# A change to a kernel

A Trainium2 kernel in raw Bass for eight cores. Each change is traced through the code before it is run; then its result is given, and at the end why.

## The reference

~~~python
import jax
import jax.numpy as jnp
from jax import lax
import numpy as np
D_MODEL = 1024
BATCH = 2
SEQ = 8192
DEPTH = 1
CHUNK = 64
LEFT_CHUNKS = 8
N_HEADS = 8
HEAD_DIM = 64
ATTN_WIDTH = N_HEADS * HEAD_DIM
POOL_WINDOWS = (2, 4, 8, 16)
POOL_GROUPS = len(POOL_WINDOWS)
POOL_WIDTH = 512
POOL_GROUP_DIM = POOL_WIDTH // POOL_GROUPS
REL_CLIP = 128
D_FF = 2816
N_BRANCHES = 2
IN_COLS = 3 * ATTN_WIDTH + POOL_WIDTH + N_BRANCHES * D_MODEL
N_ADA = 9
EPS = 1e-6
kernel_name = 'hybrid_chunk_attn_pool_block'
def rms_norm(x, g):
    xf = x.astype(jnp.float32)
    y = xf * lax.rsqrt(jnp.mean(xf * xf, axis=-1, keepdims=True) + EPS)
    return (y * g.astype(jnp.float32)).astype(x.dtype)
def modulate(h, shift, scale):
    return h * (1 + scale) + shift
def swiglu(h, w_in, w_out):
    a, b = jnp.split(h @ w_in, 2, axis=-1)
    return (jax.nn.silu(a) * b) @ w_out
def chunk_band_attention(q, k, v, q_gain, k_gain, rel_bias):
    b, s, _ = q.shape
    nc = s // CHUNK
    band = (LEFT_CHUNKS + 1) * CHUNK
    q = rms_norm(q.reshape(b, nc, CHUNK, N_HEADS, HEAD_DIM), q_gain)
    k = rms_norm(k.reshape(b, nc, CHUNK, N_HEADS, HEAD_DIM), k_gain)
    v = v.reshape(b, nc, CHUNK, N_HEADS, HEAD_DIM)
    pad = ((0, 0), (LEFT_CHUNKS, 0), (0, 0), (0, 0), (0, 0))
    kp = jnp.pad(k, pad)
    vp = jnp.pad(v, pad)
    kb = jnp.concatenate([kp[:, w:w + nc] for w in range(LEFT_CHUNKS + 1)], axis=2)
    vb = jnp.concatenate([vp[:, w:w + nc] for w in range(LEFT_CHUNKS + 1)], axis=2)
    scores = jnp.einsum('bnqhd,bnkhd->bnhqk', q, kb).astype(jnp.float32) * (HEAD_DIM ** -0.5)
    r = np.arange(CHUNK)
    j = np.arange(band)
    dist = (LEFT_CHUNKS - j // CHUNK)[None, :] * CHUNK + r[:, None] - (j % CHUNK)[None, :]
    idx = np.clip(dist, -REL_CLIP, REL_CLIP) + REL_CLIP
    bias = rel_bias[:, idx].astype(jnp.float32)
    key_chunk = np.arange(nc)[:, None] - LEFT_CHUNKS + (j // CHUNK)[None, :]
    valid = jnp.asarray(key_chunk >= 0)[None, :, None, None, :]
    scores = jnp.where(valid, scores + bias[None, None], -1e30)
    p = jax.nn.softmax(scores, axis=-1).astype(v.dtype)
    out = jnp.einsum('bnhqk,bnkhd->bnqhd', p, vb)
    return out.reshape(b, s, ATTN_WIDTH)
def multiscale_pool(u, w_group, scale):
    b, s, _ = u.shape
    ug = u.reshape(b, s, POOL_GROUPS, POOL_GROUP_DIM).astype(jnp.float32)
    cs = jnp.pad(jnp.cumsum(ug, axis=1), ((0, 0), (1, 0), (0, 0), (0, 0)))
    t = np.arange(s)[:, None]
    win = np.array(POOL_WINDOWS)[None, :]
    start = np.maximum(t + 1 - win, 0)
    count = (t + 1 - start).astype(np.float32)
    lo = cs[:, start, np.arange(POOL_GROUPS)[None, :], :]
    mean = (cs[:, 1:] - lo) / count[None, :, :, None]
    mixed = (mean - ug).astype(u.dtype)
    y = jnp.einsum('bsgc,gcd->bsgd', mixed, w_group).reshape(b, s, POOL_WIDTH)
    return y * scale
def token_mix(h, w_in, q_gain, k_gain, rel_bias, w_attn_out, w_pool_group, pool_scale, w_pool_out, w_o):
    z = h @ w_in
    a3 = 3 * ATTN_WIDTH
    q, k, v, u, ga, gb = jnp.split(
        z, [ATTN_WIDTH, 2 * ATTN_WIDTH, a3, a3 + POOL_WIDTH, a3 + POOL_WIDTH + D_MODEL], axis=-1)
    ya = chunk_band_attention(q, k, v, q_gain, k_gain, rel_bias) @ w_attn_out
    yb = multiscale_pool(u, w_pool_group, pool_scale) @ w_pool_out
    merged = jax.nn.sigmoid(ga) * ya + jax.nn.sigmoid(gb) * yb
    return merged @ w_o
def setup_inputs(seed: int = 0) -> dict:
    key = jax.random.key(seed)
    ks = jax.random.split(key, 24)
    f32 = jnp.float32
    L = DEPTH
    def nrm(k, shape, scale):
        return jax.random.normal(k, shape, f32) * scale
    def gain(k, shape):
        return 1.0 + 0.05 * jax.random.normal(k, shape, f32)
    return {
        'x': nrm(ks[0], (BATCH, SEQ, D_MODEL), 1.0),
        'c': nrm(ks[1], (BATCH, D_MODEL), 1.0),
        'w_ada': nrm(ks[2], (L, D_MODEL, N_ADA * D_MODEL), D_MODEL ** -0.5),
        'b_ada': nrm(ks[3], (L, N_ADA * D_MODEL), 0.02),
        'g_ffn1': gain(ks[4], (L, D_MODEL)),
        'w_ffn1_in': nrm(ks[5], (L, D_MODEL, 2 * D_FF), D_MODEL ** -0.5),
        'w_ffn1_out': nrm(ks[6], (L, D_FF, D_MODEL), D_FF ** -0.5),
        'g_mix': gain(ks[7], (L, D_MODEL)),
        'w_in': nrm(ks[8], (L, D_MODEL, IN_COLS), D_MODEL ** -0.5),
        'q_gain': gain(ks[9], (L, HEAD_DIM)),
        'k_gain': gain(ks[10], (L, HEAD_DIM)),
        'rel_bias': nrm(ks[11], (L, N_HEADS, 2 * REL_CLIP + 1), 0.5),
        'w_attn_out': nrm(ks[12], (L, ATTN_WIDTH, D_MODEL), ATTN_WIDTH ** -0.5),
        'w_pool_group': nrm(ks[13], (L, POOL_GROUPS, POOL_GROUP_DIM, POOL_GROUP_DIM), POOL_GROUP_DIM ** -0.5),
        'pool_scale': gain(ks[14], (L, POOL_WIDTH)),
        'w_pool_out': nrm(ks[15], (L, POOL_WIDTH, D_MODEL), POOL_WIDTH ** -0.5),
        'w_o': nrm(ks[16], (L, D_MODEL, D_MODEL), D_MODEL ** -0.5),
        'g_ffn2': gain(ks[17], (L, D_MODEL)),
        'w_ffn2_in': nrm(ks[18], (L, D_MODEL, 2 * D_FF), D_MODEL ** -0.5),
        'w_ffn2_out': nrm(ks[19], (L, D_FF, D_MODEL), D_FF ** -0.5),
    }
def reference(x, c, w_ada, b_ada, g_ffn1, w_ffn1_in, w_ffn1_out, g_mix, w_in, q_gain, k_gain,
              rel_bias, w_attn_out, w_pool_group, pool_scale, w_pool_out, w_o, g_ffn2,
              w_ffn2_in, w_ffn2_out):
    b = x.shape[0]
    cc = jax.nn.silu(c)
    for l in range(DEPTH):
        mod = (cc @ w_ada[l] + b_ada[l]).reshape(b, N_ADA, D_MODEL)
        sh1, sc1, gt1, sh2, sc2, gt2, sh3, sc3, gt3 = [mod[:, i, None, :] for i in range(N_ADA)]
        h = modulate(rms_norm(x, g_ffn1[l]), sh1, sc1)
        x = x + 0.5 * gt1 * swiglu(h, w_ffn1_in[l], w_ffn1_out[l])
        h = modulate(rms_norm(x, g_mix[l]), sh2, sc2)
        x = x + gt2 * token_mix(h, w_in[l], q_gain[l], k_gain[l], rel_bias[l], w_attn_out[l],
                                w_pool_group[l], pool_scale[l], w_pool_out[l], w_o[l])
        h = modulate(rms_norm(x, g_ffn2[l]), sh3, sc3)
        x = x + 0.5 * gt3 * swiglu(h, w_ffn2_in[l], w_ffn2_out[l])
    return x
~~~

## The kernel

This version passes the check below. Parts that the changes do not touch are left out, as marked.

~~~python
# ... lines 1 to 5 stand in the diff
F32 = mybir.dt.float32
BF16 = mybir.dt.bfloat16
AF = mybir.ActivationFunctionType
ALU = mybir.AluOpType
D = 1024
DFF = 2816
NJ = DFF // 128
TM = 2048
TB = 512
EPS = 1e-6
NCST = 184
HD = 64
VW = HD + 2
NPR = 7
ARENA_BYTES = 212736
def val(x):
    return x.get() if isinstance(x, Lazy) else x
class Bank:
    __slots__ = ("ps", "n", "kind", "base", "fixed", "last", "others", "left", "end", "ahead", "first")
    def __init__(self, ps, n=1, kind="", fixed=None):
        self.ps, self.n, self.kind, self.fixed = ps, n, kind, fixed
        self.base = None
        self.ahead = self.first = None
# ... lines 29 to 32 left out
    def all(self):
        return Lazy(self, lambda a: a, tuple(range(self.n)))
    def one(self, j):
        return Lazy(self, lambda a: a[:, j * 512:(j + 1) * 512], (j,))
    def two(self):
        return self.all().rearrange("p (a b) -> p a b", a=2)
class Lazy:
    __slots__ = ("bank", "f", "js")
    def __init__(self, bank, f, js):
        self.bank, self.f, self.js = bank, f, js
    def get(self):
        b = self.bank
        o = 0 if b.base is None else b.base
        return self.f(b.ps[:, o * 512:(o + b.n) * 512])
    def __getitem__(self, k):
        return Lazy(self.bank, lambda a: self.f(a)[k], self.js)
    def rearrange(self, pat, **kw):
        return Lazy(self.bank, lambda a: self.f(a).rearrange(pat, **kw), self.js)
    @property
    def shape(self):
        return self.get().shape
    @property
    def dtype(self):
# ... lines 56 to 62 stand in the diff
    ENG = ("pe", "act", "dve", "pool", "sp")
    CELL = 64
    def __init__(self):
        self.q = {e: [] for e in self.ENG}
        self.ops = []
        n = ARENA_BYTES // self.CELL + 2
        self.lw = np.full((4, n), -1, np.int64)
        self.lr = {}
        self.ncell = n
# ... lines 72 to 77 stand in the diff
    def _quads(self, ap):
        dt = 2 if ap.dtype == BF16 else 4
        pst = ap.ap[0][0]
        w = ap.tensor.shape[1]
# ... lines 82 to 87 left out
        for s, c in reversed(dims):
# ... lines 89 to 91 left out
            for lo, hi in ivs:
                if s <= hi - lo:
                    nxt.append((lo, hi + s * (c - 1)))
# ... lines 95 to 98 left out
    def op(self, eng, fn, reads=(), writes=(), deps=(), dma=None):
        o = Op()
        o.eng, o.fn, o.dma = eng, fn, dma
        o.marked = dma is not None
        i = len(self.ops)
        o.idx = len(self.q[eng])
        key = eng if dma is None else "D" + dma
        raw = set()
        oth = set()
        for isw, aps in ((False, reads), (True, writes)):
            for ap in aps:
# ... lines 110 to 129 left out
        for isw, aps in ((False, reads), (True, writes)):
# ... lines 131 to 171 left out
    def finalize(self):
        known = {e: {} for e in self.ENG}
        cum = {}
        for o in self.ops:
# ... lines 176 to 180 left out
            for d in sorted(o.deps, key=lambda d: -d.idx):
# ... lines 182 to 188 left out
                for a, b in d.known.items():
                    if a != o.eng and k.get(a, -1) < b:
# ... lines 191 to 193 left out
        for e in self.ENG:
            n = 0
            for o in self.q[e]:
                if o.dma is not None:
                    o.sem = o.dma
# ... lines 199 to 203 left out
                keys.add(o.sem)
        return sorted(keys)
    def emit(self, ename, eng, sems):
        for o in self.q[ename]:
# ... lines 208 to 210 left out
            if o.marked:
                ins.then_inc(sems[o.sem], 16 if o.dma is not None else 1)
    def cells(self, ap):
        _, ivs = self._quads(ap)
        out = set()
        for lo, hi in ivs:
            out.update(range(lo // self.CELL, (hi - 1) // self.CELL + 1))
        return out
    def rec(self, eng, make, reads, writes, cost, deps=(), dma=None, tab=None, size=0):
        r = Rec()
# ... lines 221 to 226 stand in the diff
        for isw, aps in ((False, reads), (True, writes)):
            for ap in aps:
                if isinstance(ap, Lazy):
                    b = ap.bank
                    banks[id(b)] = b
                    if b.first is None:
                        b.first = r
                        if b.ahead is not None:
                            pre.add(b.ahead.first)
                    elif eng == "pe":
                        pre.add(b.first)
                    for j in ap.js:
                        if b.last[j] is not None:
                            pre.add(b.last[j])
                        if isw:
                            pre.update(b.others[j])
                            b.others[j] = []
                            b.last[j] = r
                        else:
                            pre.update(o for o in b.others[j] if o.eng != eng)
                            b.others[j].append(r)
                    continue
                if ap.tensor.name != "arena":
                    continue
                for c in self.cells(ap):
                    w = self.cw.get(c)
                    if w is not None:
                        pre.add(w)
                    if isw:
                        pre.update(self.cr.get(c, ()))
                        self.cr[c] = []
                        self.cw[c] = r
                    else:
                        self.cr.setdefault(c, []).append(r)
        pre.discard(r)
        r.pre = pre
        r.need = len(pre)
        r.ready = 0.0
# ... lines 265 to 267 left out
        for p in pre:
            p.succ.append(r)
        self.recs.append(r)
        self.newest[eng] = r
# ... lines 272 to 280 stand in the diff
            if r.zone == 1:
                left1[r.eng] += 1
            else:
                strict[r.eng][r.zone // 2].append(r)
# ... lines 285 to 295 left out
        def place(b):
            if b.kind in limit:
                if kinds.get(b.kind, 0) >= limit[b.kind] or sum(kinds.values()) >= nonterm:
# ... lines 299 to 312 left out
        def when(r):
            t = r.ready
            for b in r.banks:
                if b.base is None:
# ... lines 317 to 321 left out
        def pick(e):
            f = free[e]
            if strict[e][0] or (not left1[e] and strict[e][1]):
                r = (strict[e][0] or strict[e][1])[0]
                if r.need:
# ... lines 327 to 329 left out
            if not left1[e]:
                return None
            fu, av = future[e], avail[e]
# ... lines 333 to 339 stand in the diff
                t = when(r)
                if t is None:
                    continue
                if t <= f:
                    if e == "act" and r.tab is not None and table[0] is not None and r.tab != table[0]:
# ... lines 345 to 351 stand in the diff
                    best = (t, r)
            if alt is not None:
                return (f, alt)
# ... lines 355 to 361 left out
        def push(r):
            if r.zone == 1:
                f = future[r.eng]
                k = (r.ready, r.idx, r)
# ... lines 366 to 369 left out
        for r in recs:
            if r.need == 0:
                push(r)
        n = len(recs)
        while len(out) < n:
# ... lines 375 to 404 left out
            if r.dma is not None:
                dma_free[0] = max(end, dma_free[0]) + r.size / 300e3
                end = dma_free[0] + 2.0
            r.due = t
            for b in r.banks:
                b.left -= 1
                b.end = max(b.end, end + r.lat)
                if b.left == 0:
                    for j in range(b.n):
                        hold[b.base + j] = None
                        freeat[b.base + j] = b.end
                    if b.kind in limit:
                        kinds[b.kind] -= 1
            for q in r.succ:
                q.need -= 1
                lat = (0.0 if e == q.eng == "pe" else r.lat)
                if q.eng == "pe" and e != "pe":
                    lat += 0.3
                q.ready = max(q.ready, end + lat)
                if q.need == 0:
                    push(q)
            out.append(r)
        return out
    def replay(self):
        for r in self.order():
            r.op = self.op(r.eng, r.make(), [val(x) for x in r.reads], [val(x) for x in r.writes],
                           [d.op for d in r.deps], r.dma)
    @staticmethod
    def nel(ap):
        return int(np.prod(ap.shape[1:]))
    def _dve(self, out, ins, fast):
        n = self.nel(out)
# ... lines 437 to 442 stand in the diff
        if lhsT.shape[0] == 64:
            c = c / 2
        elif 64 < n <= 128:
            c = max(c, 0.055)
        def make():
            o = val(out)
            return lambda e: e.matmul(o, lhsT=lhsT, rhs=rhs, start=start, stop=stop)
        return self.rec("pe", make, [lhsT, rhs], [out], max(c, 0.025), [after])
    def act(self, out, in_, func, scale=1.0, bias=None, after=None):
        r = [in_] + ([bias] if bias is not None else []) + ([scale] if not isinstance(scale, float) else [])
        tab = {AF.Silu: "silu", AF.Exp: "ln", AF.Ln: "ln", AF.Sigmoid: "sig"}.get(func)
        c = 0.18 + self.nel(in_) / 1200.0 + 0.09 * (len(r) - 1)
        def make():
            o, i = val(out), val(in_)
            if bias is None:
                return lambda e: e.activation(out=o, in_=i, func=func, scale=scale)
            return lambda e: e.activation(out=o, in_=i, func=func, bias=bias, scale=scale)
        return self.rec("act", make, r, [out], c, [after], tab=tab)
    def tt(self, out, in0, in1, op, eng="dve"):
        fast = all(x.dtype == BF16 for x in (out, in0, in1))
        def make():
            o, a, b = val(out), val(in0), val(in1)
            return lambda e: e.tensor_tensor(out=o, in0=a, in1=b, op=op)
        return self.rec(eng, make, [in0, in1], [out], self._dve(out, [in0, in1], fast))
    def stt(self, out, in0, scalar, in1, op0, op1, accum=None):
        r = [in0, in1] + ([scalar] if not isinstance(scalar, float) else [])
        def make():
            o, a, b = val(out), val(in0), val(in1)
            if accum is None:
                return lambda e: e.scalar_tensor_tensor(out=o, in0=a, scalar=scalar, in1=b, op0=op0, op1=op1)
            return lambda e: e.scalar_tensor_tensor(out=o, in0=a, scalar=scalar, in1=b, op0=op0, op1=op1, accum_out=accum)
        return self.rec("dve", make, r, [out] + ([accum] if accum is not None else []),
                        self._dve(out, [in0, in1], False) + 0.05)
    def ts(self, out, in0, s1, op0, eng="dve"):
        r = [in0] + ([s1] if not isinstance(s1, float) else [])
        def make():
            o, a = val(out), val(in0)
            return lambda e: e.tensor_scalar(out=o, in0=a, scalar1=s1, scalar2=None, op0=op0)
        c = self._dve(out, [in0], True) + 0.04
        return self.rec(eng, make, r, [out], c if eng == "dve" else 0.9)
    def recip(self, out, in_):
        def make():
            o, i = val(out), val(in_)
            return lambda e: e.reciprocal(out=o, in_=i)
        return self.rec("dve", make, [in_], [out], 0.2)
    def copy(self, out, in_, eng="dve"):
        def make():
            o, i = val(out), val(in_)
            return lambda e: e.tensor_copy(out=o, in_=i)
        return self.rec(eng, make, [in_], [out], self._dve(out, [in_], True))
    def memset(self, out, v, eng="dve"):
        return self.rec(eng, lambda: (lambda e: e.memset(out, v)), [], [out], 0.25)
    def load(self, q, out, in_, sem, deps=()):
        return self.rec(q, lambda: (lambda e: e.dma_start(out=out, in_=in_)), [], [out], 0.7 if q == "pool" else 0.1,
                        deps, sem, size=512 * self.nel(out))
    def store(self, q, out, in_, sem):
        return self.rec(q, lambda: (lambda e: e.dma_start(out=out, in_=in_)), [in_], [], 0.1, (), sem,
                        size=512 * self.nel(in_))
class Side:
    def __init__(self):
        self.q = deque()
    def add(self, ths):
        self.q.extend(ths)
# ... lines 506 to 510 left out
def build_nc():
    nc = bass.Bass("TRN2", target_bir_lowering=False)
    def din(name, shape):
        return nc.dram_tensor(name, list(shape), F32, kind="ExternalInput").ap()
# ... lines 515 to 529 left out
    outT = nc.dram_tensor("outT", [4, 128, 8, TB], F32, kind="ExternalOutput").ap()
    P = Prog()
    arena_cm = nc.sbuf_tensor("arena", [128, ARENA_BYTES // 2], BF16)
    psum_cm = nc.psum_tensor("ps", [128, 4096], F32)
    arena = arena_cm.__enter__()
# ... lines 535 to 541 left out
    def view(o, dt, shape):
        n = int(np.prod(shape))
        if dt == BF16:
            v = arena[:, o // 2: o // 2 + n]
        else:
            v = arena[:, o // 2: o // 2 + 2 * n].bitcast(F32)
        if len(shape) == 2:
            return v.rearrange("p (a b) -> p a b", a=shape[0])
        if len(shape) == 3:
            return v.rearrange("p (a b c) -> p a b c", a=shape[0], b=shape[1])
        return v
    CST = view(alloc(NCST * 4), F32, (NCST,))
    MRAW = view(alloc(288), F32, (72,))
    MOD = view(alloc(288), F32, (72,))
    DER = view(alloc(288), F32, (9, 8))
    ONES = view(alloc(256), BF16, (128,))
    BONES = view(alloc(256), BF16, (128,))
    EPSC = view(alloc(64), F32, (8,))
    NB = view(alloc(64), F32, (8,))
# ... lines 561 to 566 left out
    XB = [view(alloc(16384), F32, (8, TB)) for _ in range(4)]
    o_h = alloc(5 * 8192)
    H = [view(o_h + 8192 * i, BF16, (8, TB)) for i in range(5)]
    SQ = [view(alloc(2048), BF16, (2, TB)) for _ in range(2)]
    RSTD = [view(alloc(2048), F32, (TB,)) for _ in range(2)]
    TMP = [view(alloc(2048), F32, (TB,)) for _ in range(2)]
    base = off[0]
    HALO = view(alloc(16384), F32, (8, TB))
    ACTB = [view(alloc(5120), BF16, (5, TB)) for _ in range(5)]
    WOX = [view(alloc(2048), BF16, (1, D)) for _ in range(2)]
    SA = [view(alloc(1024), BF16, (TB,)) for _ in range(2)]
# ... lines 578 to 591 stand in the diff
    SQK = [view(kvb + 12416, BF16, (2 * TB,))]
    EXPB = view(o_w + 4096 * 8, BF16, (8, 256))
    UB = [view(o_h, F32, (528,)), view(o_w + 4096 * 9, F32, (528,))]
    TT = [view(o_h + 2112, F32, (528,)), view(o_h + 4224, F32, (528,))]
    MIXED = [view(o_h + 6336, BF16, (TB,)), view(o_w + 4096 * 9 + 2112, BF16, (TB,)), view(base - 4096, BF16, (TB,)),
             view(base - 2048, BF16, (TB,))]
    SG = [view(o_h + 4096 * i, F32, (2, TB)) for i in range(2)]
    TABT = view(o_h + 3 * 8192, F32, (8, 256))
    def pring(pas):
        o = o_h + 8192 * (3 if pas == 0 else 1)
        return ([view(o + 2048 * i, BF16, (2, TB)) for i in range(NPR)],
                [view(o + 2048 * NPR + 1024 * i, BF16, (4, 128)) for i in range(2)])
    def piece(i, shape=(2, D)):
        return view(o_w + 4096 * i, BF16, shape)
    heads = {}
    def pbank(n=1, kind="", fixed=None, line=None):
        b = Bank(ps, n, kind, fixed)
        if line is not None:
            b.ahead = heads.get(line)
            heads[line] = b
        return b
    def xk(b, kt):
        return HALO[:, kt, :] if b == 0 else XB[b - 1][:, kt, :]
    def xb(b):
        return HALO if b == 0 else XB[b - 1]
    def ada_load(j, slot, sem):
        return P.load("sp", slot, w_ada[j], sem)
    def ada_dot(j, slot):
        return P.stt(slot, slot, 1.0, CB[:, :], ALU.mult, ALU.mult, accum=MRAW[:, j:j + 1])
    def der(i, kind, lo, hi):
        c = 24 * i + 8 * kind
        P.tt(MOD[:, c + lo:c + hi], MRAW[:, c + lo:c + hi], CST[:, 8 + c + lo:8 + c + hi], ALU.add)
# ... lines 624 to 631 left out
    def norm_parts(b, sub, mode, sqs=None, tmps=None):
# ... lines 633 to 635 left out
        sb = pbank(fixed=6 + i % 2 if i < 2 else None)
        sbk = sb.one(0)
# ... lines 638 to 642 left out
        def sq(p):
            return lambda: P.act(sqs[p % ns][:, :, :], x[:, 2 * p:2 * p + 2, :], AF.Square)
        def st(p):
            def f():
                for q in range(2):
                    P.mm(sbk, ONES[:, :], sqs[p % ns][:, q, :], p == 0 and q == 0, p == 3 and q == 1)
            return f
        def ln():
            P.act(r, sbk, AF.Ln, bias=EPSC[:, 0:1])
            P.act(r, r, AF.Exp, scale=-0.5)
        def ap(kt):
            def f():
                t = tmps[kt % len(tmps)]
                P.stt(t, x[:, kt, :], DER[:, 3 * sub, kt:kt + 1], r, ALU.mult, ALU.mult)
                if mode == "act" or (mode == "mix" and kt % 2 == 0):
                    P.act(h[:, kt, :], t, AF.Identity, bias=DER[:, 3 * sub + 1, kt:kt + 1])
                else:
                    P.ts(h[:, kt, :], t, DER[:, 3 * sub + 1, kt:kt + 1], ALU.add, "dve")
            return f
        stats = [sq(0), sq(1), st(0), sq(2), st(1), sq(3), st(2), st(3), ln]
# ... lines 663 to 672 stand in the diff
    XR = [view(base + 17408, F32, (8, TB)), view(o_w + 4 * 4096, F32, (8, TB))]
    tiles = [w1i[half * NJ + j] for j in range(4) for half in (0, 1)]
    tiles += [w_ada[8 * s_ + k] for k in range(8) for s_ in (1, 0)]
    STAGE = [XB[2 + i // 4][:, 2 * (i % 4):2 * (i % 4) + 2, :].rearrange("p a b -> p (a b)") for i in range(8)]
    slots = STAGE + [RING[i % 6] for i in range(16)]
    tn = [0]
    def tile_load():
        n = tn[0]
        if n < len(tiles):
            tn[0] += 1
            P.load("sp", slots[n], tiles[n], "d_s%d" % n if n < 8 else "d_a%d" % ((n - 8) % 6))
    for b in range(2):
        for p in range(4):
            P.load("sp", xb(b)[:, 2 * p:2 * p + 2, :], xT[b][:, 2 * p:2 * p + 2, :], "d_x%d%d" % (b, p))
# ... lines 687 to 689 left out
    P.memset(BONES[:, :], 0.0)
    P.memset(BONES[0:64, 0:64], 1.0 / 64.0)
    P.memset(BONES[64:128, 64:128], 1.0 / 64.0)
    P.memset(EPSC[:, :], EPS)
    WARM = view(base + 16384, BF16, (TB,))
    P.memset(WARM[:, :], 0.0)
    P.act(CB[:, :], CB[:, :], AF.Silu)
    B1 = view(o_b1, F32, (8,))
    P.stt(B1, CST[:, 16:24], 1.0, CST[:, 80:88], ALU.add, ALU.mult)
    RAW = view(base + 41984, F32, (32, 16))
    SCALE = [RAW[:, 16 + kt, 0:1] for kt in range(8)]
    SHIFT = [RAW[:, 24 + kt, 0:1] for kt in range(8)]
    FIRST = [pbank(2, fixed=2 * j) for j in range(4)]
    def warm(n, bk, start, after=None):
        for _ in range(n):
            P.mm(FIRST[bk // 2].one(bk % 2), WARM[:, 0:128], WARM[:, :], start, start, after)
    for b in range(2):
        st, _ = norm_parts(b, 0, "mix")
# ... lines 708 to 747 left out
    GS = [4, 4, 4, 5, 5]
    G0 = [sum(GS[:g]) for g in range(5)]
    def ffn(w_i, w_o_, sub, blocks, side, wi_slots, wo_odd, wo_even, started=False, tail=None, last=None):
        chunks = [(g, c) for g in range(5) for c in range((GS[g] + 1) // 2)]
        nload = [0]
        def wi_load():
# ... lines 754 to 759 left out
            nt = min(2, G0[g] + GS[g] - j0)
            sa, sb = wi_slots[k % 2]
            for s, o in ((sa, 0), (sb, NJ)):
                P.load("pool", piece(s)[:, 0:nt, :], w_i[o + j0:o + j0 + nt].rearrange("j p c -> p j c"), "d_w%d" % s)
        ucnt = [0]
        def unit(k, jj, b, done=None):
            g, c = chunks[k]
            sa, sb = wi_slots[k % 2]
            jl = 2 * c + jj
            pb = pbank(2, line="ff") if done is None else FIRST[done]
            if done is None:
                for s, o in ((sa, 0), (sb, 1)):
# ... lines 772 to 779 stand in the diff
            nk = min(4, GS[g])
            for i in range(2):
                P.load("pool", piece(sl[i])[:, :, :],
                       w_o_[(G0[g] + 2 * i) * 128:(G0[g] + 2 * i + 2) * 128].rearrange("(j p) c -> p j c", p=128),
                       "d_w%d" % sl[i])
            if GS[g] == 5:
                P.load("pool", WOX[g % 2][:, :, :],
                       w_o_[(G0[g] + 4) * 128:(G0[g] + 5) * 128].rearrange("(j p) c -> p j c", p=128), "d_wx%d" % (g % 2))
        def wo_t(g, jl, n):
            if jl == 4:
                return WOX[g % 2][:, 0, n * 128:(n + 1) * 128]
            sl = wo_odd if g % 2 else wo_even
            return piece(sl[jl // 2])[:, jl % 2, n * 128:(n + 1) * 128]
        def outproj(g, b, n):
# ... lines 794 to 801 stand in the diff
            return wi_load()
        def body():
            if started:
                nload[0] = 2
# ... lines 806 to 822 left out
            for g in range(5):
                if g > 0:
                    wo_load(g)
                    for c in range((GS[g] + 1) // 2):
                        wi_load()
                        for jj in range(min(2, GS[g] - 2 * c)):
# ... lines 829 to 837 left out
                else:
                    if last is not None:
                        last()
# ... lines 841 to 847 stand in the diff
        sq4 = SQ + [view(scr + 2048 * i, BF16, (2, TB)) for i in range(2)]
        tmp4 = TMP + [view(scr + 4096 + 2048 * i, F32, (TB,)) for i in range(2)]
        for b in range(first, last + 1):
            v = 4 * (bi + b - first)
            st, ap = norm_parts(b, sub, "mix", sq4, tmp4)
            for u, f in ((v - 6, st[:2]), (v - 5, st[2:4]), (v - 4, st[4:] + ap[:4]), (v - 3, ap[4:])):
# ... lines 854 to 857 left out
    def g0_norms(v, slots):
        for f in slots.get(v, []):
# ... lines 860 to 874 left out
            ada_step()
    def last_1():
        while ada_j[0] < 72:
# ... lines 878 to 892 stand in the diff
        for p in range(4):
            P.load("sp", XB[b - 1][:, 2 * p:2 * p + 2, :], xT[b][:, 2 * p:2 * p + 2, :], "d_x%d%d" % (b, p))
        if b == 2:
# ... lines 896 to 902 left out
    ready = {}
    def w_src(key):
        kind = key[0]
        if kind == "K":
            return [(slice(0, 2), w_in[4 + 2 * key[1]:6 + 2 * key[1]].rearrange("j p c -> p j c"))]
        if kind == "Q":
            return [(slice(0, 2), w_in[2 * key[1]:2 + 2 * key[1]].rearrange("j p c -> p j c"))]
        if kind == "U":
            return [(slice(0, 2), w_in[12 + 2 * key[1]:14 + 2 * key[1]].rearrange("j p c -> p j c"))]
        if kind == "A":
            return [(slice(0, 2), w_in[16 + 2 * key[1]:18 + 2 * key[1]].rearrange("j p c -> p j c"))]
        if kind == "B":
            return [(slice(0, 2), w_in[24 + 2 * key[1]:26 + 2 * key[1]].rearrange("j p c -> p j c"))]
        if kind == "P":
            return [(slice(0, 2), w_ap[2 * key[1]:2 + 2 * key[1]].rearrange("j p c -> p j c"))]
        if kind == "O":
            return [(slice(0, 2), w_o[2 * key[1]:2 + 2 * key[1]].rearrange("j p c -> p j c"))]
    def pump():
        while wq and free:
            key = wq.popleft()
            i = free.popleft()
            ready[key] = i
            if key[0] == "V":
                P.load("pool", piece(i, (4, TB)), w_v[:, 4 * key[1]:4 * key[1] + 4, :], "d_w%d" % i)
            else:
                P.load("pool", piece(i), w_src(key)[0][1], "d_w%d" % i)
    def release(*keys):
        for k in keys:
            free.append(ready.pop(k))
        pump()
    for p_ in range(2):
        for k in ("K", "V", "U", "Q"):
            wq.extend([(k, 0, p_), (k, 1, p_)])
        for c in range(4):
            wq.extend([("A", c, p_), ("B", c, p_), ("P", c, p_)])
        wq.extend([("O", c, p_) for c in range(4)])
# ... lines 939 to 962 stand in the diff
            d = VV[sl][:, t, :, HD:VW]
            P.memset(d, 1.0, "pool")
            if b == 0:
                P.ts(d, d, flag, ALU.mult, "pool")
    def vee(b, pas):
# ... lines 968 to 982 stand in the diff
            w = piece(ready[("U", g // 2, pas)])
            for kt in range(8):
                P.mm(bk[:, 16 * g:16 * g + 16], w[:, g % 2, kt * 128:(kt + 1) * 128], HT[:, kt, :], kt == 0, kt == 7)
        P.ts(UT.rearrange("p a b -> p (a b)"), bk[:, 0:64], flag, ALU.mult)
    def you(b, pas):
        yb_ = YP[(b - 1) % 2]
        for g in range(4):
            bk = pbank(line="u").one(0)
            w = piece(ready[("U", g // 2, pas)])
# ... lines 992 to 999 stand in the diff
                sh = 1 << st
                lo = 2 * sh - 1
                dst = TT[st % 2]
                P.tt(dst[:, lo:528], src[:, lo:528], src[:, lo - sh:528 - sh], ALU.add)
                src = dst
            P.stt(MIXED[g][:, :], src[:, 16:528], 1.0 / (2 << g), u[:, 16:528], ALU.mult, ALU.subtract)
            if b == 1:
                t16 = TT[(g + 1) % 2]
                P.tt(t16[:, 0:16], src[:, 16:32], CST[:, 112 + 16 * g:128 + 16 * g], ALU.mult)
# ... lines 1009 to 1018 stand in the diff
        for i in range(4):
            n0 = ((b - 1) % 2 * 4 + i)
            eb = EXPB[:, 2 * i:2 * i + 2, :]
            for u in range(5):
                pt = PR[(5 * n0 + u) % NPR]
                sb = pbank(2, "sc", line="sc")
                for (t, co, lo, hi) in AU[u]:
                    kb, tl_ = (b - 1, 4 + t) if t < 0 else (b, t)
                    for e in range(2):
                        r = slice(64 * e, 64 * e + 64)
                        P.mm(sb.one(e)[:, co:co + hi - lo], KT[SLOT[kb]][r, i, tl_ * 128:(tl_ + 1) * 128],
                             q[r, i, lo:hi], True, True)
                e_ = P.act(pt, sb.two(), AF.Exp, scale=0.125)
                for (t, co, lo, hi) in AU[u]:
                    w = hi - lo
                    if t == -1:
                        P.tt(pt[:, :, 0:128], pt[:, :, 0:128], eb[:, :, 128:256], ALU.mult)
                    elif t >= 0:
                        m = min(w, 256)
                        P.tt(pt[:, :, co:co + m], pt[:, :, co:co + m], eb[:, :, 0:m], ALU.mult)
                    if t < 0:
                        P.memset(pt[0:64, :, co + w - 64:co + w], 0.0, "pool")
            av = pbank(2, "pv", line="pv")
            for e in range(2):
                for m in range(4):
                    parts = [(u, t, co + 128 * m - lo) for u in range(5) for (t, co, lo, hi) in AU[u]
                             if lo <= 128 * m < hi]
                    for n_, (u, t, c0) in enumerate(parts):
                        kb, tl_ = (b - 1, 4 + t) if t < 0 else (b, t)
                        P.mm(av.one(e)[:, VW * m:VW * m + HD + 1], PR[(5 * n0 + u) % NPR][:, e, c0:c0 + 128],
# ... lines 1049 to 1061 stand in the diff
        for c in range(4):
            ga, gb, wap = (piece(ready[(k, c, pas)]) for k in ("A", "B", "P"))
            for f in range(2):
                n = 2 * c + f
                for mb in range(2):
                    b = 2 * pas + 1 + mb
                    p1 = pbank(2, "gx", line="gx")
                    p2 = pbank(2, "gy", line="gy")
                    for o, w in ((0, ga), (1, gb)):
                        for kt in range(8):
                            P.mm(p1.one(o), w[:, f, kt * 128:(kt + 1) * 128], H[b][:, kt, :], kt == 0, kt == 7,
                                 after if it and kt == 0 else None)
                    for o, src in ((0, QT[mb]), (1, YP[mb])):
                        for k in range(4):
                            P.mm(p2.one(o), wap[:, f, o * 512 + k * 128:o * 512 + (k + 1) * 128], src[:, k, :],
# ... lines 1077 to 1084 stand in the diff
        mb = (b - 1) % 2
        w = piece(ready[("O", c, pas)])
        pb = pbank(2)
# ... lines 1088 to 1096 stand in the diff
        if pas == 0:
            kq("K", 0, pas)
            vee(0, pas)
        kq("K", b1, pas)
# ... lines 1101 to 1103 left out
        kq("K", b2, pas)
        release(("K", 0, pas), ("K", 1, pas))
# ... lines 1106 to 1121 left out
                wo_job(b, c, pas)
        release(*[("O", c, pas) for c in range(4)])
    sl = list(free)
    assert len(sl) == 8
# ... lines 1126 to 1133 stand in the diff
    pre2()
    body2()
    P.replay()
    keys = P.finalize()
    stores = {}
    for o in P.q["sp"]:
        if o.dma is not None and o.dma.startswith("d_st"):
            stores[o.dma] = o.count
    sem_cms = {k: nc.semaphore(k) for k in keys}
    sems = {k: cm.__enter__() for k, cm in sem_cms.items()}
    with nc.Block() as block:
        @block.sync
        def _(e):
            P.emit("sp", e, sems)
# ... lines 1148 to 1169 left out
def _prep(inp):
# ... lines 1171 to 1177 left out
    idx = np.clip(i - k, -128, 128) + 128
# ... lines 1179 to 1241 left out
~~~

## The check

Each version is built for the chip and then run in the instruction-level simulator with its race detector on. The run must end, and the outputs must be finite and agree with the reference within bounds. A version can fail by a data race, a semaphore race, a deadlock, NaN or inf, wrong values, a read of memory that it has not written, or a refusal by the build. The simulator fills memory that was never written with NaN and refuses most reads of bytes that still belong to an earlier tile.

## Change 1, to the kernel above

~~~diff
--- before.py
+++ after.py
@@ -1,5 +1,6 @@
 import numpy as np
 from collections import deque
+from contextlib import contextmanager
 import concourse.bass as bass
 import concourse.mybir as mybir
 from concourse.bass_utils import run_bass_kernel_spmd
@@ -56,7 +57,7 @@
         return F32
 class Rec:
     __slots__ = ("eng", "make", "reads", "writes", "deps", "dma", "cost", "lat", "tab", "idx", "zone", "banks", "succ",
-                 "need", "ready", "tail", "size", "op", "pre", "due")
+                 "need", "ready", "size", "op", "pre", "due", "rank")
 class Op:
     __slots__ = ("eng", "fn", "deps", "idx", "sem", "count", "dma", "known", "waits", "marked")
 class Prog:
@@ -72,6 +73,7 @@
         self.pacc = {}
         self.recs = []
         self.zone = 0
+        self.level = 2
         self.cw = {}
         self.cr = {}
         self.newest = {}
@@ -221,6 +223,7 @@
         r.eng, r.make, r.reads, r.writes, r.dma, r.cost, r.tab, r.size = eng, make, reads, writes, dma, cost, tab, size
         r.deps = [d for d in deps if d is not None]
         r.idx, r.zone, r.succ, r.op = len(self.recs), self.zone, [], None
+        r.rank = (self.level, r.idx)
         r.lat = 0.25 if eng == "pe" else 0.12
         pre = set(r.deps)
         banks = {}
@@ -272,9 +275,6 @@
         return r
     def order(self, nonterm=3):
         recs = self.recs
-        for r in reversed(recs):
-            t = max((q.tail for q in r.succ), default=0.0)
-            r.tail = t + r.cost + r.lat + (4.0 if r.dma is not None else 0.0)
         strict = {e: ([deque(), deque()]) for e in self.ENG}
         left1 = {e: 0 for e in self.ENG}
         for r in recs:
@@ -333,7 +333,7 @@
             while fu and fu[0][0] <= f:
                 x = fu.pop(0)
                 av.append(x[2])
-            av.sort(key=lambda r: (-r.tail, r.idx))
+            av.sort(key=lambda r: r.rank)
             best = None
             alt = None
             for r in av:
@@ -345,7 +345,7 @@
                         if alt is None:
                             alt = r
                         continue
-                    if alt is not None and r.tail < alt.tail - 6.0:
+                    if alt is not None and r.rank[0] > alt.rank[0]:
                         return (f, alt)
                     return (f, r)
                 if best is None or t < best[0]:
@@ -437,6 +437,14 @@
         if any(isinstance(x, Lazy) for x in ins) or not fast:
             return (n + 155) / 960.0
         return (n / 2 + 150) / 960.0
+    def room(self, r, aps):
+        for ap in aps:
+            for c in self.cells(ap):
+                for p in self.cr.get(c, ()):
+                    if p is not r and p not in r.pre:
+                        r.pre.add(p)
+                        r.need += 1
+                        p.succ.append(r)
     def mm(self, out, lhsT, rhs, start, stop, after=None):
         n = self.nel(rhs)
         c = n / 2400.0 + 0.0025
@@ -578,14 +586,14 @@
     o_w = alloc(40960)
     CB = view(o_w + 4096 * 9, F32, (D,))
     ADA_E = view(o_w + 4096 * 8, F32, (D,))
-    ADA_O = [view(base + 16384 + 4 * 5120, F32, (D,)), view(base - 12288, F32, (D,))]
+    ADA_O = [view(base + 41984, F32, (D,)), view(base - 12288, F32, (D,))]
     def ada_slot(j):
         return ADA_E if j % 2 == 0 else ADA_O[0 if j < 24 else 1]
     kvb = base
-    KT = [view(kvb + o, BF16, (4, TB)) for o in (0, 14464, 22784)]
-    VV = [view(kvb + o, BF16, (4, 8, VW)) for o in (4096, 18560, 26880)]
+    KT = [view(kvb + o, BF16, (4, TB)) for o in (0, 14464, 26880)]
+    VV = [view(kvb + o, BF16, (4, 8, VW)) for o in (4096, 18560, 30976)]
     MRG = [view(kvb + o, BF16, (8, TB)) for o in (0, 14464)]
-    QT = [view(kvb + 31104 + 4096 * i, BF16, (4, TB)) for i in range(2)]
+    QT = [view(kvb + o, BF16, (4, TB)) for o in (22784, 35200)]
     YP = [view(kvb + 39296 + 4096 * i, BF16, (4, TB)) for i in range(2)]
     assert kvb + 47488 <= o_w
     RK = view(kvb + 8320, F32, (2 * TB,))
@@ -663,10 +671,16 @@
         if ns == 4:
             stats = [sq(p) for p in range(4)] + [st(p) for p in range(4)] + [ln]
         return stats, [ap(kt) for kt in range(8)]
+    @contextmanager
+    def level(n):
+        old, P.level = P.level, n
+        yield
+        P.level = old
     def norm_all(b, sub, mode="mix"):
         st, ap = norm_parts(b, sub, mode)
-        for f in st + ap:
-            f()
+        with level(1):
+            for f in st + ap:
+                f()
     P.load("sp", CST[:, :], cst_d, "d_cst")
     P.load("sp", CB[:, :], cb_d, "d_cb")
     RING = [view(o_h + 16384 + 4096 * i, F32, (D,)) for i in range(6)]
@@ -772,8 +786,9 @@
                     for kt in range(8):
                         P.mm(pb.one(o), piece(s)[:, jj, kt * 128:(kt + 1) * 128], H[b][:, kt, :], kt == 0, kt == 7)
             s = SA[ucnt[0] % 2]
-            P.act(s, pb.one(0), AF.Silu)
-            P.tt(ACTB[jl][:, b, :], s, pb.one(1), ALU.mult)
+            with level(0):
+                P.act(s, pb.one(0), AF.Silu)
+                P.tt(ACTB[b][:, jl, :], s, pb.one(1), ALU.mult)
             ucnt[0] += 1
         def wo_load(g):
             sl = wo_odd if g % 2 else wo_even
@@ -794,8 +809,9 @@
             pb = pbank(2)
             for dn in range(2):
                 for jl in range(GS[g]):
-                    P.mm(pb.one(dn), wo_t(g, jl, n + dn), ACTB[jl][:, b, :], jl == 0, jl == GS[g] - 1)
-            for dn in range(2):
+                    P.mm(pb.one(dn), wo_t(g, jl, n + dn), ACTB[b][:, jl, :], jl == 0, jl == GS[g] - 1)
+            with level(0):
+              for dn in range(2):
                 P.stt(xk(b, n + dn), pb.one(dn), DER[:, 3 * sub + 2, n + dn:n + dn + 1], xk(b, n + dn),
                       ALU.mult, ALU.add)
         def pre():
@@ -841,7 +857,7 @@
                     for b in blocks:
                         for n in range(0, 8, 2):
                             outproj(g, b, n)
-                            tail(b, n)
+                        tail(b)
         return pre, body
     def norm_slots(first, last, sub, bi, lo, scr):
         slots = {}
@@ -878,15 +894,14 @@
             ada_step()
         P.zone = 1
         P.load("sp", TABT[:, :, :], tab_d, "d_tab")
-    def tail_1(b, n):
-        if n == 6 and b == 0:
-            P.ts(NB, CST[:, 176:184], -1.0, ALU.mult)
-            for h in range(8):
-                P.act(EXPB[:, h, :], TABT[:, h, :], AF.Exp, bias=NB[:, h:h + 1])
-        if n == 6 and b <= 2:
+    def tail_1(b):
+        if b <= 2:
             norm_all(b, 1)
             if b == 0:
                 P.copy(HT[:, :, :], H[0][:, :, TB - 16:TB])
+                P.ts(NB, CST[:, 176:184], -1.0, ALU.mult)
+                for h in range(8):
+                    P.act(EXPB[:, h, :], TABT[:, h, :], AF.Exp, bias=NB[:, h:h + 1])
     _, body1 = ffn(w1i, w1o, 0, [0, 1, 2, 3, 4], dict(g0=g0_1, g0end=g0end_1, unit=unit_1, op=lambda: None),
                    [(0, 1), (2, 3)], (4, 5), (6, 7), started=True, tail=tail_1, last=last_1)
     for b in range(2, 5):
@@ -939,24 +954,27 @@
     SLOT = [0, 1, 2, 0, 1]
     flag = CST[:, 110:111]
     def kq(kind, b, pas):
+        with level(1):
+            kq_(kind, b, pas)
+    def kq_(kind, b, pas):
         for c in range(2):
             w = piece(ready[(kind, c, pas)])
             pb = pbank(2, "kq", line="kq")
+            dst, g = (KT[SLOT[b]], 105) if kind == "K" else (QT[(b - 1) % 2], 104)
+            dst = dst[:, 2 * c:2 * c + 2, :]
             for f in range(2):
                 for kt in range(8):
                     P.mm(pb.one(f), w[:, f, kt * 128:(kt + 1) * 128], H[b][:, kt, :], kt == 0, kt == 7)
-            P.act(SQK[0], pb.all(), AF.Square)
-            sb = pbank(2)
-            for f in range(2):
-                P.mm(sb.one(f), BONES[:, :], SQK[0][:, f * TB:(f + 1) * TB], True, True)
-            P.act(RK, sb.all(), AF.Ln, bias=EPSC[:, 0:1])
-            P.act(RK, RK, AF.Exp, scale=-0.5)
-            if kind == "K":
-                dst, g = KT[SLOT[b]], 105
-            else:
-                dst, g = QT[(b - 1) % 2], 104
-            P.stt(dst[:, 2 * c:2 * c + 2, :], pb.two(), CST[:, g:g + 1], RK.rearrange("p (a b) -> p a b", a=2),
-                  ALU.mult, ALU.mult)
+            P.room(pb.first, [dst])
+            with level(0):
+                P.act(SQK[0], pb.all(), AF.Square)
+                sb = pbank(2)
+                for f in range(2):
+                    P.mm(sb.one(f), BONES[:, :], SQK[0][:, f * TB:(f + 1) * TB], True, True)
+                P.act(RK, sb.all(), AF.Ln, bias=EPSC[:, 0:1])
+                P.act(RK, RK, AF.Exp, scale=-0.5)
+                P.stt(dst, pb.two(), CST[:, g:g + 1], RK.rearrange("p (a b) -> p a b", a=2),
+                      ALU.mult, ALU.mult)
     def v_ones(b):
         sl = SLOT[b]
         for t in range(4):
@@ -968,15 +986,17 @@
         v_ones(b)
         for t in range(4):
             bk = pbank().one(0)
+            dst = VV[SLOT[b]][:, t, :, 0:HD]
             for kt in range(8):
                 w = piece(ready[("V", kt // 4, pas)], (4, TB))
                 P.mm(bk, H[b][:, kt, t * 128:(t + 1) * 128], w[:, kt % 4, :], kt == 0, kt == 7)
-            dst = VV[SLOT[b]][:, t, :, 0:HD]
+            P.room(bk.bank.first, [dst])
             src = bk.rearrange("p (a b) -> p a b", b=HD)
-            if b == 0:
-                P.ts(dst, src, flag, ALU.mult)
-            else:
-                P.copy(dst, src)
+            with level(0):
+                if b == 0:
+                    P.ts(dst, src, flag, ALU.mult)
+                else:
+                    P.copy(dst, src)
     def u_tail(pas):
         bk = pbank().one(0)
         for g in range(4):
@@ -992,8 +1012,10 @@
             for kt in range(8):
                 P.mm(bk, w[:, g % 2, kt * 128:(kt + 1) * 128], H[b][:, kt, :], kt == 0, kt == 7)
             u = UB[g % 2]
+            P.room(bk.bank.first, [u[:, 0:528]])
             P.copy(u[:, 0:16], UT[:, g, :])
-            P.act(u[:, 16:528], bk, AF.Copy)
+            with level(0):
+                P.act(u[:, 16:528], bk, AF.Copy)
             P.copy(UT[:, g, :], u[:, 512:528])
             src = u
             for st in range(g + 1):
@@ -1009,10 +1031,14 @@
                 P.tt(MIXED[g][:, 0:16], t16[:, 0:16], u[:, 16:32], ALU.subtract)
             yk = pbank().one(0)
             P.mm(yk, WPG[:, g, :], MIXED[g][:, :], True, True)
-            P.ts(yb_[:, g, :], yk, CST[:, 106 + g:107 + g], ALU.mult)
+            with level(0):
+                P.ts(yb_[:, g, :], yk, CST[:, 106 + g:107 + g], ALU.mult)
     AU = [[(-1, 0, 0, 512)], [(0, 0, 0, 512)], [(-2, 0, 0, 384), (-4, 384, 0, 128)],
           [(1, 0, 128, 512), (3, 384, 384, 512)], [(-3, 0, 0, 256), (2, 256, 256, 512)]]
     def attention(b, pas):
+        with level(1):
+            return attention_(b, pas)
+    def attention_(b, pas):
         PR, OT = pring(pas)
         q = QT[(b - 1) % 2]
         e_ = None
@@ -1049,13 +1075,16 @@
                              VV[SLOT[kb]][:, tl_, 2 * i + e, 0:HD + 1], n_ == 0, n_ == len(parts) - 1)
             acc = av.all().rearrange("p (e c) -> p e c", e=2)[:, :, 0:4 * VW].rearrange("p e (q d) -> p e q d", d=VW)
             o, r = OT[n0 % 2], RD[n0 % 2]
-            P.recip(r, acc[:, :, :, HD])
-            P.tt(o.rearrange("p q (e d) -> p e q d", e=2), acc[:, :, :, 0:HD],
-                 r.unsqueeze(3).broadcast_to([128, 2, 4, HD]), ALU.mult)
+            P.room(av.first, [o[:, :, :]])
+            with level(0):
+                P.recip(r, acc[:, :, :, HD])
+                P.tt(o.rearrange("p q (e d) -> p e q d", e=2), acc[:, :, :, 0:HD],
+                     r.unsqueeze(3).broadcast_to([128, 2, 4, HD]), ALU.mult)
             bk = pbank().one(0)
             for m in range(4):
                 P.mm(bk[:, 128 * m:128 * m + 128], o[:, m, :], IDN[:, :], True, True)
-            P.copy(q[:, i, :], bk)
+            with level(0):
+                P.copy(q[:, i, :], bk)
         return e_
     def gates(pas, after):
         it = 0
@@ -1077,8 +1106,9 @@
                                  k == 0, k == 3, after if k == 0 else None)
                     s = SG[it % 2]
                     it += 1
-                    P.act(s, p1.two(), AF.Sigmoid, after=after)
-                    P.tt(s, s, p2.two(), ALU.mult)
+                    with level(0):
+                        P.act(s, p1.two(), AF.Sigmoid, after=after)
+                        P.tt(s, s, p2.two(), ALU.mult)
                     P.tt(MRG[mb][:, n, :], s[:, 0, :], s[:, 1, :], ALU.add)
             release(("A", c, pas), ("B", c, pas), ("P", c, pas))
     def wo_job(b, c, pas):
@@ -1088,9 +1118,10 @@
         for dn in range(2):
             for kt in range(8):
                 P.mm(pb.one(dn), w[:, dn, kt * 128:(kt + 1) * 128], MRG[mb][:, kt, :], kt == 0, kt == 7)
-        for dn in range(2):
-            P.stt(xk(b, 2 * c + dn), pb.one(dn), DER[:, 5, 2 * c + dn:2 * c + dn + 1], xk(b, 2 * c + dn),
-                  ALU.mult, ALU.add)
+        with level(0):
+            for dn in range(2):
+                P.stt(xk(b, 2 * c + dn), pb.one(dn), DER[:, 5, 2 * c + dn:2 * c + dn + 1], xk(b, 2 * c + dn),
+                      ALU.mult, ALU.add)
     pump()
     for pas in range(2):
         b1, b2 = 2 * pas + 1, 2 * pas + 2
@@ -1126,8 +1157,9 @@
     def g0_2(bi, u):
         if u == 0 and bi < 3:
             norm_all(bi + 2, 2)
-    def tail_2(b, n):
-        P.store("sp", outT[b - 1][:, n:n + 2, :], XB[b - 1][:, n:n + 2, :], "d_st%d" % ((b * 4 + n // 2) % 8))
+    def tail_2(b):
+        for n in range(0, 8, 2):
+            P.store("sp", outT[b - 1][:, n:n + 2, :], XB[b - 1][:, n:n + 2, :], "d_st%d" % ((b * 4 + n // 2) % 8))
     pre2, body2 = ffn(w3i, w3o, 2, [1, 2, 3, 4], dict(g0=g0_2, g0end=lambda: None, unit=lambda: None, op=lambda: None, zone=2),
                       [(sl[0], sl[1]), (sl[2], sl[3])], (sl[6], sl[7]), (sl[4], sl[5]), tail=tail_2)
     norm_all(1, 2)
~~~

### Trace

1. Hunks in order.
- Import of `contextmanager`.
- `Rec` loses slot `tail`, gains `rank`; `Prog` gains `level = 2`; `rec` sets `r.rank = (self.level, r.idx)`.
- `order` drops the tail computation; `pick` sorts by `rank`, and the table-switch test compares levels.
- New `room` adds edges from recorded readers of given cells to a record.
- `ADA_O[0]` moves from base+36864 to base+41984; `KT[2]`, `VV[2]` and both `QT` move.
- `level` context manager; `norm_all` at level 1.
- `unit`/`outproj` index `ACTB[b][:, jl]` instead of `ACTB[jl][:, b]`; evacuations run at level 0.
- `tail(b)` is called once per block; `tail_1` reorders EXPB after the norm; `tail_2` stores four slices in a loop.
- `kq`, `vee`, `you`, `attention`, `gates` and `wo_job` get levels; the first four get `room`.

2. Slots and names. `order` no longer writes `r.tail`, and the printed readers (`av.sort`, the `alt` test) now use `rank`. A reader of `tail` in omitted lines would raise, but none is printed. `rank` is a pair with a unique index, so sorting never compares records. `level` is defined in `build_nc` before any nested function using it is called. The `return` inside `with level(1)` in `attention` exits the manager normally, and nested levels restore `old`. The narrower indentation of `for dn` under `with level(0):` is valid Python.

3. Does the new priority change dataflow? Every `rec` still gathers `pre` from writers (`cw`) and readers (`cr`), and a record is pushed only when `q.need == 0`. Any chosen order therefore keeps RAW, WAR and WAW as recorded. `replay` calls `op` in the chosen order, and `op` derives dependencies from the real access patterns. A changed order alone cannot make an unordered access; the engines keep explicit waits through `finalize`.

4. Can `room` form a cycle? Its edges run from a reader `p` in `self.cr` to `r`, a bank's first matmul. A cycle needs a `p` recorded after `r` that depends on it.
- `kq`: between `pb.first` and `P.room(pb.first, [dst])` only matmuls reading `w` and `H[b]` are recorded. `dst` is KT or QT, at kvb+0 to kvb+39296; H lies at `o_h`, below base. No overlap.
- `vee`: same reads, `dst` in VV. For b=0, `P.ts(d, d, flag...)` reads cells shared with `dst`, but its own write then sets `self.cr[c] = []`, and it precedes the matmuls.
- `you`: `UB[0]` is `o_h`..+2112, inside H[0]; the matmuls read H[b] with b≥1, at `o_h`+8192 onward. `UB[1]` is piece 9, and weight pieces come from the eight-entry free list (`assert len(sl) == 8`). Whether that list ever holds 9 is not printed, but a weight there would already be overwritten by `UB[1]`.
- `attention`: the matmuls read PR and VV; OT starts 14336 bytes after PR, beyond the 7×2048 PR buffers.
All edges run forward in index. `p not in r.pre` prevents double counting of `need`, and `succ` is appended exactly once with it.

5. New KV layout in bytes from kvb: KT0 0–4096; VV0 4096–8320 (4·8·66·2 = 4224); RK 8320–12416; SQK 12416–14464; KT1 14464–18560; VV1 18560–22784; QT0 22784–26880; KT2 26880–30976; VV2 30976–35200; QT1 35200–39296; YP 39296–47488. No overlap. MRG[0] 0–8192 and MRG[1] 14464–22656 cover only slots 0 and 1. `SLOT = [0,1,2,0,1]` keeps block 2 in slot 2, which pass 1 needs for b=3; MRG of pass 0 does not touch it. QT and YP, read by `gates`, also lie outside MRG. This closes by arithmetic.

6. ACTB. Each is (5, TB). New first index b is 0..4, second jl is 0..4; group 4 uses jl=4. Readers `ACTB[b][:, jl, :]` in `outproj` match the writer in `unit`. All five buffers are now live from group 0 (block 4 uses ACTB[4] = base+36864–41984), which collides with the old `ADA_O[0]`; the move vacates exactly that range. XR[0] is base+17408–33792; the `done` unit of block 0 now writes ACTB[0] jl 0..3 (base+16384–20480), and accesses to shared cells are ordered.

7. New `ADA_O[0]`: base+41984–46080, exactly the two WOX buffers (2×2048), and over `RAW` (32·16·4 = 2048 bytes at base+41984). Is it overwritten while live?
WOX is loaded only `if GS[g] == 5`, that is g=3 and g=4; the old slot met ACTB[4] as jl=4 also first in g=3. Slot 0 serves odd j < 24; the start-up `tiles` already bring j=0..15 through STAGE/RING, leaving 17, 19, 21, 23. The gate of sub 0 is j=16..23, needed by the first `outproj`, before g=3.
RAW, with SCALE and SHIFT, belongs to the opening norms. Its last reader and the first `ada_load` into slot 0 are in omitted lines, so their record order is not shown. Later norms read `DER`, not RAW, in the printed `ap`. No printed read of RAW follows an ADA load; this stays a residual risk, and its failure would be wrong values.

8. `tail_1`. Was n==6 the last slice? `range(0, 8, 2)` ends at 6, so `tail(b)` follows the same outproj. `norm_all(0,1)` writes H[0] before `P.copy(HT, H[0]...)`. EXPB reads TABT at H[3], loaded in `last_1`; norms write only H[0..2] here. EXPB lies over ADA_E, and `last_1` drains `ada_j` to 72 first. PR of pass 0 overwrites TABT only after the EXPB reads, by `cr`. Order safe.

9. b=1 gives d_st4..7, b=2 gives d_st0..3, b=3 d_st4..7, b=4 d_st0..3, as before; each slice's store is recorded after all its block's updates. The count remains two per semaphore, and `stores[o.dma] = o.count` takes the last.

10. Bank starvation: could priority fill PSUM with banks whose evacuation needs another bank? Nonterminal kinds are capped by `sum(kinds.values()) >= nonterm`, 3 pairs or 6 banks, leaving two. Uncapped banks must drain alone.
- kq's `sb`: its Ln needs RK free, whose last reader is the preceding `stt`; `room` made that `dst` free before its bank started.
- `you`'s `bk`: `room` on `u` covers the copy.
- `yk` writes YP without `room`: in pass 1 YP was read by pass-0 gates. MIXED needs TT[0] (`o_h`+2112–4224), which spans SG[0] and SG[1] (4096 each). TT's write waits for the last adds of both, so the `p2` matmuls reading YP are done before `yk` starts.
- attention's `bk`: QT copy is in place, evacuated at level 0; `av` waits for OT by `room`.
- `norm_all` for blocks 3 and 4: `ln` fills RSTD, two buffers, before the H writes that wait on PR; both banks drain.
- `p2` of mb=1 could start before QT[1][:, 3] exists, waiting on a `pv`; `after` holds it until the last Exp, and pv at level 1 outranks gates at level 2. The caps in `limit` are not printed, so this is not fully closed.

11. Operand legality: no instruction form is new; engines are unchanged, and the moved offsets are multiples of 64, satisfying the SBUF page's element alignment. ACT tables: the `alt` rule only postpones a switch, and the record list is finite.

12. Weighing. The scheduler change keeps recorded order, the layouts are disjoint, and `room` edges run forward. The riskiest new access is `ADA_O[0]` over RAW and WOX; WOX is closed by `if GS[g] == 5`, and RAW is supported only by the printed use of `DER`. Next is a bank stall under the new ranks, limited by `nonterm=3`. The forecast is a pass, with a build-time deadlock and wrong values as the residual cases.

Verdict before the run: it passes the check (chance of passing: 79 in 100).

### Result

The version passed the check. It also gave the right result on a Trainium2 chip.

## Why change 1 passed

A near version produced NaN or inf:

~~~text
NonfiniteError: arena has 126 nan elements, 0.1922607421875%
~~~

From that version to this one:

~~~diff
--- before.py
+++ after.py
@@ -587,5 +587,5 @@
     CB = view(o_w + 4096 * 9, F32, (D,))
     ADA_E = view(o_w + 4096 * 8, F32, (D,))
-    ADA_O = [view(base + 16384 + 4 * 5120, F32, (D,)), view(base - 12288, F32, (D,))]
+    ADA_O = [view(base + 41984, F32, (D,)), view(base - 12288, F32, (D,))]
     def ada_slot(j):
         return ADA_E if j % 2 == 0 else ADA_O[0 if j < 24 else 1]
~~~

The change turns `ACTB` around: `ACTB[jl][:, b, :]` becomes `ACTB[b][:, jl, :]`. Before, `ACTB[4]` held only the fifth unit of a group, and `GS = [4, 4, 4, 5, 5]` gives one first at g=3. Now it holds block 4's activations from group 0 on.

The old `ADA_O[0]` lay at base + 16384 + 4 * 5120 = base+36864, 4096 bytes in fp32, which is all of `ACTB[4]` for jl 0 to 3. The odd `w_ada` tiles below 24 that the start-up `tiles` list does not bring in (17, 19, 21 and 23) go into that slot, and `ada_dot` writes its products back into it. The recorder orders these writes but cannot notice that they destroy activations still wanted.

The near version differs only in that address. Its message counts 126 NaN, 0.1922607421875%, so 65536 elements were examined: 128 × 512, the shape of one `ACTB[b][:, jl, :]` slice. Fp32 bytes read as bf16 make half the elements low halves; about 1 in 256 has an all-ones exponent, or 128. The likely reader is the `outproj` matmul of block 4; the message names only the arena.

`view(base + 41984, F32, (D,))` puts the slot over the two `WOX` buffers, which are loaded only `if GS[g] == 5`. The rule comes from the code.

The trace in hindsight. Step 6 decided it: it saw that `ACTB[4]` is live from group 0 and that the old `ADA_O[0]` lies in it. Its "the move vacates exactly that range" is false by a little: the slot was base+36864–40960, 4096 of the buffer's 5120 bytes, leaving out jl=4. Step 1 is also wrong that both `QT` move: `QT[1]` was at kvb + 31104 + 4096 = kvb+35200 and stays there, so only `QT[0]` moves; the layout in step 5 is right.

Step 7 placed the new slot rightly over `WOX` and `RAW`, but the order of the last `RAW` read and the first load into the slot rests on left-out lines. So do the `done` block in step 6, the free list in step 4 and the caps in `limit` in step 10.

The pass settles these for the built schedule: neither the `RAW` overlap nor a bank stall did harm. The chip run also gave the right result.

To carry over. When a change swaps the indices of a set of buffers, work out again from which group on each buffer is live, and check in bytes every scratch view that borrowed one while it was idle.
